# A change to a kernel

A Trainium2 kernel in raw Bass. Each change is traced through the code before it is run; then its result is given, and at the end why.

## The inputs

From the reference program:

~~~python
D_MODEL = 1024
BATCH = 1
SEQ = 512
DEPTH = 1
HEAD_DIM = 64
RWKV_HEADS = 8
RWKV_WIDTH = RWKV_HEADS * HEAD_DIM
DECAY_LORA = 32
AAA_LORA = 32
ATTN_HEADS = 8
ATTN_WIDTH = ATTN_HEADS * HEAD_DIM
MIX_WIDTH = RWKV_WIDTH + ATTN_WIDTH
Q_RANK = 256
KV_RANK = 128
IDX_HEADS = 4
IDX_DIM = 64
TOPK_MAX = 256
Q_BLOCK = 128
NORM_EPS = 1e-6
LN_EPS = 1e-5
GN_EPS = 64e-5
SHIFT_SIZES = [RWKV_WIDTH, RWKV_WIDTH, RWKV_WIDTH, DECAY_LORA, AAA_LORA]
SHIFT_COLS = sum(SHIFT_SIZES)
IN_SIZES = [SHIFT_COLS, RWKV_WIDTH, Q_RANK, KV_RANK, IDX_DIM, IDX_HEADS, ATTN_WIDTH]
IN_COLS = sum(IN_SIZES)
SHIFT_SPLITS = np.cumsum(SHIFT_SIZES)[:-1].tolist()
IN_SPLITS = np.cumsum(IN_SIZES)[:-1].tolist()
D_A = D_MODEL
K_A = 3
D_B = D_MODEL
K_B = 31
N_MEM = 256
N_HEADS = 4
HEAD_DIM_2 = D_MODEL // N_HEADS
D_ATT = N_HEADS * HEAD_DIM_2
N_BRANCH = 3
D_FF = 2816
K_F = 3
EPS = 1e-6
IN_SPLITS_2 = (3 * D_A, 3 * D_A + 2 * D_B, 3 * D_A + 2 * D_B + D_ATT)
_drawn_inputs = setup_inputs
def setup_inputs(seed=0):
    out = dict(first_inputs(seed))
    for name, value in second_inputs(seed + 1).items():
        if name != "x":
            out[name + "_2"] = value
    return out
def setup_inputs(seed=0):
    import zlib
    import numpy as np
    out = dict(_drawn_inputs(seed))
    spreads = {}
    factors = {'k_k': 200.0,
     'gn_b': 5.464,
     'q_norm_g': 4.515,
     'kv_norm_g': 7.221,
     'kidx_g': 4.918,
     'kidx_b': 8.0,
     'norm_mix_g_2': 2.976,
     'norm_mem_g_2': 25.097,
     'b_gate_2': 8.0,
     'conv_b_bias_2': 18.218,
     'ln_b_g_2': 63.256,
     'ln_b_b_2': 64.0,
     'norm_ffn_g_2': 13.893,
     'norm_final_g_2': 22.62,
     'w_up': 2.744,
     'gn_g': 3.164}
    for name, (base, spread) in spreads.items():
        noise = np.random.default_rng([zlib.crc32(name.encode()), seed]).standard_normal(out[name].shape)
        drawn = base * np.exp(spread * noise) if base else spread * noise
        out[name] = __import__('jax').numpy.asarray(drawn.astype(out[name].dtype))
    for name, factor in factors.items():
        out[name] = (out[name] * factor).astype(out[name].dtype)
    return out
~~~

## The kernel

This version passes the check below. Parts that the changes do not touch are left out, as marked.

~~~python
from contextlib import ExitStack
import numpy as np
import concourse.bass as bass
from concourse import mybir
F32 = mybir.dt.float32
F32R = mybir.dt.float32r
ALU = mybir.AluOpType
ACT = mybir.ActivationFunctionType
X_AXIS = mybir.AxisListType.X
P = 128
D = 1024
T = 512
CH = D // P
NT = T // P
HD = 64
NH = 8
NI = NH // 2
MEM = 256
# ... lines 19 to 30 left out
def weight_units():
    units = []
    def add(what, i, pieces, nk=CH, k0=0):
        units.append((what, i, nk, [(at, w, col, n, k0) for at, w, col, n in pieces]))
# ... lines 35 to 38 left out
        for what, col in (("r", C_R), ("k", C_K), ("v", C_V), ("g", C_G)):
            add(what, half, [(0, "w_in", col + 256 * half, 256)])
# ... lines 41 to 51 stand in the diff
        for i in range(4):
            add("pg", i, [(0, "w_in_2", C2_PG + D * branch + 256 * i, 256)])
# ... lines 54 to 59 left out
    for i in range(4):
        add("q2", i, [(0, "w_in_2", C2_Q + 256 * i, 256)])
    add_u(1)
    gated(2, "w_att_out_2")
    for i in range(4):
        add("gb", i, [(0, "w_in_2", C2_GB + 256 * i, 256)])
# ... lines 66 to 78 left out
    return units
# ... lines 80 to 90 left out
MIX_ORDER = [*range(NI, CH), *range(NI)]
def build(nc, dram, out):
    units = weight_units()
    NU = len(units)
    ctx = ExitStack()
    with ctx:
        base = -(-nc.sbuf_base // 32) * 32
        def at(name, offset, shape, dt=F32):
            return nc.alloc_sbuf_tensor_at(name, [P] + shape, dt, offset=base + offset)
        sems = {}
        def sem(name):
            if name not in sems:
                sems[name] = ctx.enter_context(nc.semaphore(name))
            return sems[name]
# ... lines 105 to 108 left out
        op_hi = at("op_hi", 81920, [CH, T], F32R)
# ... lines 110 to 117 left out
        R0 = 133504
# ... lines 119 to 124 left out
        x_scaled = at("x_scaled", R0 + 16384, [NT, D])
        par_rows = at("par_rows", R0 + 32768, [PARAM_TILES, P])
        gain_rows = at("gain_rows", R0 + 36864, [P])
        sq_row = at("sq_row", 67584, [D])
        ar = at("ar", R0, [NI, 2, T])
        bt = at("bt", R0 + 16384, [NI, T])
        kt = at("kt", R0 + 24576, [NI, T])
        vf = at("vf", R0 + 32768, [NI, T])
        gate_r = at("gate_r", R0 + 40960, [NI, T])
        gate_a = at("gate_a", R0 + 49152, [NI, T])
        tok = [[at(f"tok{j}_{s}", R0 + 57344 + 6144 * s + 2048 * j, [T]) for j in range(3)] for s in range(2)]
        lora = at("lora", R0 + 57344, [T])
        prep = [at(f"prep{j}", R0 + 59392 + 2080 * j, [4 * 129 + 4]) for j in range(4)]
        qd = at("qd", R0 + 69632, [2, T])
        ckv = at("ckv", R0 + 73728, [T])
        kidx = at("kidx", R0 + 75776, [T])
# ... lines 141 to 148 left out
        state = at("state", R0 + 77824, [NI, HD])
# ... lines 150 to 164 left out
        rs_gn = at("rs_gn", R0, [NI, T])
        sq_gn = at("sq_gn", R0 + 57344, [NI, T])
        op2_hi = at("op2_hi", R0, [CH, T], F32R)
        op2_lo = at("op2_lo", R0 + 16384, [CH, T], F32R)
        mem_tok = at("mem_tok", 16384, [2, D])
        memT = at("memT", 24576, [CH, MEM])
        sq_mem = at("sq_mem", 32768, [CH, MEM])
        memn = at("memn", R0 + 69632, [CH, MEM])
        memn_hi = at("memn_hi", R0 + 16384, [CH, MEM], F32R)
        memn_lo = at("memn_lo", R0 + 24576, [CH, MEM], F32R)
        sq_g = at("sq_g", R0 + 32768, [CH, T])
        conv_b = at("conv_b", R0 + 32768, [CH, T])
        work = at("work", R0 + 49152, [CH, T])
        sq2 = at("sq2", R0 + 49152, [CH, T])
        merged_hi = at("merged_hi", R0 + 32768, [CH, T], F32R)
        merged_lo = at("merged_lo", R0 + 49152, [CH, T], F32R)
        sq_f = at("sq_f", R0, [CH, T])
        pad_a = at("pad_a", R0 + 73728, [KA - 1 + T])
# ... lines 183 to 192 stand in the diff
        sig_f = [tmp[1], tmp[2]]
        act_hi = at("act_hi", R0, [FC, T], F32R)
        act_lo = at("act_lo", R0 + 45056, [16, T], F32R)
        act_lo2 = at("act_lo2", 65536, [FC - 16, T], F32R)
        sq3 = at("sq3", 81920, [CH, T])
        out_tok = [at(f"out_tok{s}", R0 + 4096 * s, [D]) for s in range(NT)]
# ... lines 199 to 217 left out
        def take(eng, key):
            n = seq[key]
            eng.wait_ge(full[n % BANKS], n // BANKS + 1)
            return ps[n % BANKS]
        def evac(ins, key):
            ins.then_inc(free[seq[key] % BANKS], 1)
# ... lines 224 to 226 left out
        def filled(eng, key):
            n = seq[key]
            eng.wait_ge(full[n % BANKS], n // BANKS + 1)
        raw_count, tot = [], [0, 0]
        for u, (_, _, _, pieces) in enumerate(units):
            tot[u % 2] += 16 * len(pieces)
            raw_count.append(tot[u % 2])
# ... lines 234 to 241 stand in the diff
                j = ("mu_r", "mu_k", "mu_v", "mu_wa").index(name)
# ... lines 243 to 255 left out
        for name, col, src in par_src:
            row, n, a = PARAM_AT[name], src.shape[0], 0
            while a < n:
# ... lines 259 to 265 left out
        def _(pe):
# ... lines 267 to 278 left out
            def transposes(key, blocks, rows=P):
                b = bank(key)
                for j, src in enumerate(blocks):
                    mm = nc.tensor.transpose(b[:, j * P:j * P + rows], src, ident[0:rows, 0:rows])
                done(mm, key)
            def sum_chunks(key, sq, n, width, ready):
                b = bank(key)
                for c in range(n):
                    pe.wait_ge(sem(ready), c + 1)
# ... lines 288 to 290 left out
            def next_unit(what):
                u = unit[0]
                unit[0] += 1
                assert units[u][0] == what, (units[u], what)
# ... lines 295 to 297 left out
            def sum_some(key, sq, first, last):
                b = bank(key) if first == 0 else ps[seq[key] % BANKS]
                for c in range(first, last):
                    pe.wait_ge(sem("sq_" + key), c + 1)
                    mm = nc.tensor.matmul(b[:, :], ones[:, :], sq[:, c, :], start=c == 0, stop=c == CH - 1)
                if last == CH:
                    done(mm, key)
# ... lines 305 to 314 left out
            def plain(t):
                return lambda k, width: t[:, k, 0:width]
            def unit_tiles(what, i, xh, xl, width=T, tiles=2, ready=None, branch=None, order=range(CH)):
                u = next_unit(what)
                keys = [(what, i, m) if branch is None else (what, branch, i, m) for m in range(tiles)]
                if ready is None:
                    for m in range(tiles):
                        b = bank(keys[m])
                        done(tile(b, u, m * P, width, xh, xl), keys[m])
                else:
                    bs = [bank(key) for key in keys]
                    for n, k in enumerate(order):
                        if ready == "xnT":
                            evacuated(pe, ("xnT", k))
                        else:
                            pe.wait_ge(sem(ready), n + 1)
                        for m in range(tiles):
                            mm = tile(bs[m], u, m * P, width, xh, xl, start=n == 0, stop=n == CH - 1, ks=[k])
                            if n == CH - 1:
                                done(mm, keys[m])
                unit_last[u] = keys[-1]
# ... lines 336 to 343 left out
            oh, ol = op_hi, plain(op_lo)
# ... lines 345 to 467 left out
            for c in range(NT):
# ... lines 469 to 516 left out
                for odd in range(2):
                    for i2 in range(2):
                        evacuated(pe, ("gb", c, odd, i2))
                        evacuated(pe, ("gk", c, odd, i2))
                for odd in range(2):
# ... lines 522 to 524 left out
                    b = bank(("scan_x", c, odd))
# ... lines 526 to 530 left out
                    done(mm, ("scan_x", c, odd))
                for odd in range(2):
                    evacuated(pe, ("dinv", c, 6, odd))
                    evacuated(pe, ("scan_x", c, odd))
# ... lines 535 to 565 left out
                done(nc.tensor.matmul(b[:, :], pair_ones[:, :], y_scan[:, i, :], start=True, stop=True), ("gn_mean", i))
            for i in range(NI):
# ... lines 568 to 583 stand in the diff
                for t in range(2):
                    o = b[:, t * 256:t * 256 + 256]
                    for k in range(CH):
                        h, l = memn_hi[:, k, t * P:t * P + P], memn_lo[:, k, t * P:t * P + P]
                        nc.tensor.matmul(o, h, w_hi[u % 2][:, k, :], start=k == 0, stop=False)
                        nc.tensor.matmul(o, h, w_lo[u % 2][:, k, :], start=False, stop=False)
# ... lines 590 to 595 stand in the diff
                for m in range(2):
                    evacuated(pe, ("q2", h, m))
                    evacuated(pe, ("kT", h, m))
                for qt in range(NT):
                    b = bank(("s2", h, qt))
                    for k in range(2):
                        mm = nc.tensor.matmul(b[:, 0:MEM], work[:, 2 * h + k, qt * P:qt * P + P], memK[:, 2 * h + k, :],
                                              start=k == 0, stop=k == 1)
                    done(mm, ("s2", h, qt))
            def mem_probs(h):
                for qt in range(NT):
                    pe.wait_ge(sem("prob2_ready"), NT * h + qt + 1)
                    transposes(("p2T", h, qt), [prob2[qt][:, k * P:k * P + P] for k in range(2)])
            def mem_out(h):
                evacuated(pe, ("vm", h))
                for qt in range(NT):
                    evacuated(pe, ("p2T", h, qt))
                for d in range(2):
                    b = bank(("oc", h, d))
                    for k in range(2):
                        mm = nc.tensor.matmul(b[:, :], memV[:, k, 256 * h + P * d:256 * h + P * d + P], prob2T[:, k, :],
                                              start=k == 0, stop=k == 1)
                    done(mm, ("oc", h, d))
            unit_tiles("q2", 0, oh, ol)
            unit_tiles("q2", 1, oh, ol)
            mem_scores(0)
            unit_tiles("q2", 2, oh, ol)
            mem_probs(0)
            mem_scores(1)
            unit_tiles("q2", 3, oh, ol)
# ... lines 626 to 628 left out
            unit_tiles("u", 1, oh, ol)
# ... lines 630 to 632 left out
            unit_tiles("pg", 0, oh, ol, branch=2)
            mem_out(2)
            mem_probs(3)
            unit_tiles("u", 2, oh, ol)
            mem_out(3)
            def gated(branch):
# ... lines 639 to 642 left out
                for i in range(4):
                    if branch < 2 or i:
                        unit_tiles("pg", i, oh, ol, branch=branch)
                    unit_tiles("y", i, mh, ml, branch=branch, ready=None if i or branch == 2 else f"op2_ready{branch}")
                    if branch == 2 and i:
                        unit_tiles("u", 2 + i, oh, ol)
                    if branch == 0 and i == 1:
                        sum_chunks("ln_mean", conv_b, CH, T, "conv_ready")
                    if branch == 0 and i == 2:
                        sum_chunks("ln_var", sq2, CH, T, "sq_ln")
            gated(2)
            for i in range(4):
                unit_tiles("gb", i, oh, ol)
# ... lines 656 to 668 left out
            for i in range(4):
                bs = None
                for k0 in (0, 8, 16):
# ... lines 672 to 674 left out
                    if i == 0:
                        pe.wait_ge(sem("act_ready"), k0 + units[u][2])
# ... lines 677 to 695 left out
        def slot_used(eng, u):
            key = unit_last[u]
            if key[0] == "down_used":
                eng.wait_ge(sem("down_used"), key[1])
            else:
                filled(eng, key)
        @block.sync
        def _(sp):
# ... lines 704 to 733 left out
            for u in range(first_phase2_unit, NU):
# ... lines 735 to 741 left out
        def _(pool):
# ... lines 743 to 786 left out
            for qt in range(1, NT):
                v = score[:, qt, qt * P:qt * P + P]
# ... lines 789 to 795 stand in the diff
                pool.wait_ge(lo_ready, u)
                nc.gpsimd.tensor_tensor(w_lo[u % 2][:, 0:nk, :], w_raw[u % 2][:, 0:nk, :],
                                        w_hi[u % 2][:, 0:nk, :].bitcast(F32), ALU.subtract).then_inc(lo_ready, 1)
        @block.scalar
        def _(act):
            A = nc.scalar.activation
            split = [0]
            def split_hi(upto):
                while split[0] <= min(upto, NU - 1):
                    u = split[0]
                    split[0] += 1
                    nk = units[u][2]
                    act.wait_ge(w_arrived[u % 2], raw_count[u])
                    if u >= 2:
                        slot_used(act, u - 2)
                    A(w_hi[u % 2][:, 0:nk, :], w_raw[u % 2][:, 0:nk, :], ACT.Copy).then_inc(hi_ready, 1)
            roots = [0]
            def root(t=rs[:, :]):
                roots[0] += 1
                act.wait_ge(sem("var_ready"), roots[0])
                A(t, t, ACT.Sqrt).then_inc(sem("rs_ready"), 1)
# ... lines 817 to 820 left out
            root(rs_x)
            act.wait_ge(sem("rs_ready"), 1)
            for t in range(1, NT, 2):
                A(x_scaled[:, t, :], x_tok[:, t, :], ACT.Copy, scale=rs_x[:, t:t + 1]).then_inc(sem("x_scaled1"), 1)
            split_hi(0)
            evacuated(act, "gain")
            for c in range(CH):
                A(op_hi[:, c, :], take(act, ("xnT", c))[:, :], ACT.Copy, scale=gain[:, c:c + 1]).then_inc(sem("xn_hi"), 1)
# ... lines 829 to 831 left out
            for m in range(2):
                b = take(act, ("qd", 0, m))
                A(prep[m][:, 0:T], b[:, :], ACT.Square).then_inc(sem("sq_q"), 1)
                evac(A(qd[:, m, :], b[:, :], ACT.Copy), ("qd", 0, m))
# ... lines 836 to 838 left out
            evac(A(ckv[:, :], b[:, :], ACT.Copy), ("kvi", 0, 0))
            evac(A(kidx[:, :], take(act, ("kvi", 0, 1))[:, :], ACT.Copy), ("kvi", 0, 1))
            split_hi(3)
            for c in range(CH):
                evac(A(x_res[:, c, :], take(act, ("xT", c))[:, :], ACT.Copy), ("xT", c))
            act.wait_ge(sem("derived"), 1)
            def unshifted(key, dst, col):
                A(dst, take(act, key)[:, :], ACT.Copy, scale=omm[:, col:col + 1]).then_inc(sem("unshifted"), 1)
# ... lines 847 to 850 left out
            root()
            root()
# ... lines 853 to 900 left out
            def attention_start():
                evac(A(wukT[:, :, :], take(act, "wukT")[:, :].rearrange("p (i r) -> p i r", i=NI), ACT.Copy), "wukT")
                for i in range(NI):
                    evac(A(qT[:, i, :], take(act, ("q", i))[:, :], ACT.Copy), ("q", i))
                evac(A(ckv_tok[:, :, :], take(act, "ckv_tok")[:, :].rearrange("p (i r) -> p i r", i=NT), ACT.Copy), "ckv_tok")
# ... lines 906 to 908 left out
            def attention_step(h):
                if h + 2 < NH:
                    absorbed_query(h + 2)
                for q in range(NT):
                    b = take(act, ("pT", h, q))[:, 0:P * (q + 1)].rearrange("p (k t) -> p k t", t=P)
                    evac(A(probT[:, 0:q + 1, q * P:q * P + P], b, ACT.Copy), ("pT", h, q))
                if h + 1 < NH:
                    exps(h + 1)
                evac(A(o_lat[h % 2][:, :], take(act, ("ol", h))[:, :], ACT.Copy), ("ol", h))
            act.wait_ge(sem("relu_used"), 12)
            for i in range(NI):
# ... lines 920 to 923 left out
                if i:
                    filled(act, ("bonus", i - 1))
# ... lines 926 to 936 left out
            for c in range(CH):
                b = take(act, ("memT", c))
                A(sq_mem[:, c, :], b[:, 0:MEM], ACT.Square).then_inc(sem("sq_mem"), 1)
                evac(A(memT[:, c, :], b[:, 0:MEM], ACT.Copy), ("memT", c))
            act.wait_ge(sem("prep_ready"), NI)
            for c in range(NT):
                for j in range(3):
                    evac(A(tok[c % 2][j][:, :], take(act, ("tok", c, j))[:, :], ACT.Copy), ("tok", c, j))
                if c == 0:
                    root()
                    act.wait_ge(sem("memn_scaled"), 1)
                    u = first_phase2_unit
                    split_hi(u + 1)
                for odd in range(2):
                    evac(A(xs_t[odd], take(act, ("scan_x", c, odd))[:, 0:256], ACT.Copy), ("scan_x", c, odd))
                for odd in range(2):
                    evac(A(us_t[odd], take(act, ("scan_u", c, odd))[:, 0:256], ACT.Copy), ("scan_u", c, odd))
                for odd in range(2):
                    rows = slice(HD * odd, HD * odd + HD)
                    b = take(act, ("yT", c, odd))
                    evac(A(y_scan[rows, :, c * P:c * P + P], b[rows, :].rearrange("p (i t) -> p i t", i=NI), ACT.Copy),
                         ("yT", c, odd))
            for i in range(NI):
                evacuated(act, ("gn_mean", i))
# ... lines 961 to 974 stand in the diff
                for c in (2 * i, 2 * i + 1):
                    evacuated(act, ("wout", i, c % 2))
                    A(sq2[:, c, :], x_res[:, c, :], ACT.Square).then_inc(sem("sq_y"), 1)
                    A(sq_g[:, c, :], x_res[:, c, :], ACT.Square, scale=pcol("final_g", c)).then_inc(sem("sq_yg"), 1)
            root()
            root(rs_mix)
# ... lines 981 to 990 stand in the diff
                    evacuated(act, ("u", i - 1, 0))
                evac(A(u_sig, take(act, ("u", i, 1))[:, :], ACT.Sigmoid), ("u", i, 1))
                after_unit()
            def mem_query(i):
                for m in range(2):
                    evac(A(work[:, 2 * i + m, :], take(act, ("q2", i, m))[:, :], ACT.Copy), ("q2", i, m))
                after_unit()
            def mem_exp(h):
                for qt in range(NT):
                    act.wait_ge(sem("max2_ready"), NT * h + qt + 1)
                    if h:
                        filled(act, ("p2T", h - 1, qt))
                    b = take(act, ("s2", h, qt))
                    evac(A(prob2[qt][:, :], b[:, 0:MEM], ACT.Exp, scale=1.0 / 16, bias=negmax[:, qt:qt + 1],
                           accum_out=sums[:, qt:qt + 1]), ("s2", h, qt))
            def gate(branch, i, before):
                for m in range(2):
                    if before is not None:
                        evacuated(act, ("y", *before, m))
                    evac(A(gates[m][:, :], take(act, ("pg", branch, i, m))[:, :], ACT.Sigmoid,
                           bias=pcol("b_gate_2", 8 * branch + 2 * i + m)), ("pg", branch, i, m))
                after_unit()
# ... lines 1013 to 1024 left out
            def gate_steps(branch, before):
                for i in range(4):
# ... lines 1027 to 1030 left out
                    filled(act, ("y", branch, i, 1))
                    after_unit()
# ... lines 1033 to 1036 left out
                    if branch == 0 and i == 1:
                        evacuated(act, "ln_mean")
                        for c in range(CH):
                            A(sq2[:, c, :], conv_b[:, c, :], ACT.Square).then_inc(sem("sq_ln"), 1)
                    if branch == 0 and i == 2:
                        root()
# ... lines 1043 to 1048 left out
            for i in range(4):
                for m in range(2):
                    evac(A(work[:, 2 * i + m, :], take(act, ("gb", i, m))[:, :], ACT.Copy), ("gb", i, m))
                after_unit()
                if i % 2:
                    u_gate(6 + i // 2)
            for i in range(8):
                if i:
                    evacuated(act, ("cv", i - 1, 1))
                evac(A(tmp[0][:, 0:T], take(act, ("cv", i, 0))[:, :], ACT.Copy), ("cv", i, 0))
                filled(act, ("cv", i, 1))
                after_unit()
            gate_steps(0, (2, 3))
            gate_steps(1, (0, 3))
            for i in range(4):
                filled(act, ("wo2", i, 1))
                after_unit()
# ... lines 1066 to 1068 left out
            root()
            for i in range(FC):
                for m in range(2):
                    if i >= 2:
                        act.wait_ge(sem("act_ready"), i - 1)
                    A(conv_f[i % 2][m][:, 0:T], take(act, ("up", i, m))[:, :], ACT.Copy,
                      scale=pcol("conv_ffn_w_2", 4 * FC + FC * m + i)).then_inc(sem("tap_ready"), 1)
                after_unit()
                evacuated(act, ("up", i, 0))
                A(sig_f[i % 2][:, 0:T], conv_f[i % 2][0][:, 0:T], ACT.Sigmoid).then_inc(sem("cg_sig"), 1)
            for i in range(4):
                for n in range(3):
                    slot_used(act, u)
                    after_unit()
# ... lines 1083 to 1085 left out
            root()
            for g in range(2):
                for t in range(0, NT, 2):
                    evac(A(out_tok[t][:, g * T:g * T + T], take(act, ("out", t, g))[:, :], ACT.Copy), ("out", t, g))
        @block.vector
        def _(dve):
            V = nc.vector
            steps = [0]
            def link(ins):
                steps[0] += 1
                ins.then_inc(sem("dve_steps"), 1)
# ... lines 1097 to 1103 stand in the diff
                    dve.wait_ge(hi_ready, u + 1)
                    if u >= 2:
                        slot_used(dve, u - 2)
                    V.tensor_tensor(w_lo[u % 2][:, 0:nk, :], w_raw[u % 2][:, 0:nk, :],
                                    w_hi[u % 2][:, 0:nk, :].bitcast(F32), ALU.subtract).then_inc(lo_ready, 1)
            roots = [0]
            def variance(key, width, scale, eps):
# ... lines 1111 to 1113 left out
                V.reciprocal(rs[:, 0:width], rs[:, 0:width]).then_inc(sem("var_ready"), 1)
                roots[0] += 1
                dve.wait_ge(sem("rs_ready"), roots[0])
            def parts(src, hi, lo, name):
                link(V.tensor_copy(hi, src))
                V.tensor_tensor(lo, src, hi.bitcast(F32), ALU.subtract).then_inc(sem(name), 1)
# ... lines 1120 to 1127 left out
            link(V.tensor_scalar(rs_x, rs_x, 1.0 / D, NORM_EPS, ALU.mult, ALU.add))
            V.reciprocal(rs_x, rs_x).then_inc(sem("var_ready"), 1)
            roots[0] += 1
            evac(V.tensor_copy(gain, take(dve, "gain")[:, 0:CH]), "gain")
            dve.wait_ge(sem("rs_ready"), roots[0])
            for t in range(0, NT, 2):
                V.tensor_scalar(x_scaled[:, t, :], x_tok[:, t, :], rs_x[:, t:t + 1], None, ALU.mult).then_inc(sem("x_scaled0"), 1)
            split_lo(0)
            evacuated(dve, "gain")
            for c in range(CH):
                b = take(dve, ("xnT", c))
                dve.wait_ge(sem("xn_hi"), c + 1)
                evac(V.scalar_tensor_tensor(op_lo[:, c, :], b[:, :], gain[:, c:c + 1], op_hi[:, c, :].bitcast(F32), ALU.mult,
                                            ALU.subtract), ("xnT", c))
            split_lo(1)
# ... lines 1143 to 1148 left out
            filled(dve, ("qd", 0, 1))
            split_lo(2)
            filled(dve, ("kvi", 0, 1))
            split_lo(3)
# ... lines 1153 to 1290 left out
            for i in range(NI):
# ... lines 1292 to 1298 left out
                V.tensor_tensor(cum, cum, mid.unsqueeze(2).to_broadcast([P, NT, P + 1]), ALU.subtract)\
# ... lines 1300 to 1304 left out
                link(V.reciprocal(rs[:, :], rs[:, :]))
# ... lines 1306 to 1329 left out
            for c in range(NT):
                for odd in range(2):
                    hs = slice(NI * odd, NI * odd + NI)
                    for name, dst in (("gb", g_b), ("gk", g_k)):
# ... lines 1334 to 1341 left out
                    evacuated(dve, ("gb", c, odd, 0))
                    evacuated(dve, ("gb", c, odd, 1))
# ... lines 1344 to 1350 left out
                if c == 0:
                    for k in range(CH):
                        evacuated(dve, ("memT", k))
                    variance("ss_mem", MEM, 1.0 / D, EPS2)
                    for k in range(CH):
# ... lines 1356 to 1361 stand in the diff
                        b = take(dve, ("w", c, lev, odd))[:, :].rearrange("p (i t) -> p i t", i=NI)
                        evac(V.tensor_tensor(wprod[:, hs, :], b, mask_lev[:, lev, :].unsqueeze(1).to_broadcast([P, NI, P]), ALU.mult),
                             ("w", c, lev, odd))
                    for odd in range(2):
                        hs = slice(NI * odd, NI * odd + NI)
                        for name, dst in (("dinv", inv), ("dinvT", invT))[0:2 if lev < 6 else 1]:
                            b = take(dve, (name, c, lev, odd))[:, :].rearrange("p (i t) -> p i t", i=NI)
# ... lines 1369 to 1377 stand in the diff
                        b = take(dve, ("p", c, odd))[rows, 0:256].rearrange("p (i d) -> p i d", i=NI)
                        f = dec[rows, :].rearrange("p (i c) -> p i c", i=NI)[:, :, c]
                        evac(V.tensor_tensor(state[rows, :, :], b, f.unsqueeze(2).to_broadcast([HD, NI, HD]), ALU.mult), ("p", c, odd))
            def rwkv_lo(i):
# ... lines 1382 to 1387 stand in the diff
                evac(V.scalar_tensor_tensor(y, b[:, :], -1.0 / HD, y, ALU.mult, ALU.add), ("gn_mean", i))
# ... lines 1389 to 1398 stand in the diff
                dve.wait_ge(sem("mix_hi"), i + 1)
                V.tensor_tensor(op_lo[:, NI + i, :], gate_a[:, i, :], op_hi[:, NI + i, :].bitcast(F32), ALU.subtract)\
                    .then_inc(sem("mix_ready"), 1)
            dve.wait_ge(sem("rs_ready"), roots[0])
            for i in range(NI):
                y = y_scan[:, i, :]
                link(V.scalar_tensor_tensor(y, y, pcol("gn_g", i), rs_gn[:, i, :], ALU.mult, ALU.mult))
                link(V.scalar_tensor_tensor(y, y, pcol("gn_b", i), bonus_v[:, i, :], ALU.add, ALU.add))
                V.tensor_tensor(gate_r[:, i, :], y, gate_r[:, i, :], ALU.mult).then_inc(sem("gn_ready"), 1)
                dve.wait_ge(sem("gn_ready"), i + 1)
                if i:
# ... lines 1410 to 1419 stand in the diff
                    x = x_res[:, 2 * i + m, :]
                    evac(V.tensor_tensor(x, b[:, :], x, ALU.add), (what, i, m))
            link(V.tensor_copy(memn_hi[:, :, :], memn[:, :, :]))
# ... lines 1423 to 1429 stand in the diff
            variance("y", T, 1.0 / D, NORM_EPS)
            evac(V.tensor_tensor(rs_mix, take(dve, "yg")[:, :], rs[:, :], ALU.mult), "yg")
            evacuated(dve, "yg")
            link(V.tensor_tensor(rs_mix, rs_mix, rs[:, :], ALU.mult))
            link(V.tensor_scalar(rs_mix, rs_mix, 1.0 / D, EPS2, ALU.mult, ALU.add))
            V.reciprocal(rs_mix, rs_mix).then_inc(sem("var_ready"), 1)
            roots[0] += 1
            def mix_norm(c):
                x = x_res[:, c, :]
                link(V.scalar_tensor_tensor(x, x, pcol("final_g", c), rs[:, :], ALU.mult, ALU.mult))
                if c == 0:
                    dve.wait_ge(sem("rs_ready"), roots[0])
# ... lines 1442 to 1453 stand in the diff
            def conv_taps(n):
# ... lines 1455 to 1469 left out
            def u_input(i):
# ... lines 1471 to 1473 left out
                b = take(dve, ("u", i, 0))
# ... lines 1475 to 1481 stand in the diff
                        b = take(dve, ("s2", h, n))
                        link(V.tensor_reduce(negmax[:, n:n + 1], b[:, 0:MEM], X_AXIS, ALU.max, negate=True))
                        V.tensor_scalar(negmax[:, n:n + 1], negmax[:, n:n + 1], 1.0 / 16, None, ALU.mult).then_inc(sem("max2_ready"), 1)
                    if n:
                        q = n - 1
                        evacuated(dve, ("s2", h, q))
                        link(V.reciprocal(rsum[:, q:q + 1], sums[:, q:q + 1]))
                        V.tensor_scalar(prob2[q][:, :], prob2[q][:, :], rsum[:, q:q + 1], None, ALU.mult).then_inc(sem("prob2_ready"), 1)
            def mem_probs(h):
                for q in range(NT):
                    b = take(dve, ("p2T", h, q))[:, 0:MEM].rearrange("p (k t) -> p k t", t=P)
                    evac(V.tensor_copy(prob2T[:, :, q * P:q * P + P], b), ("p2T", h, q))
            def mem_out(h):
                for d in range(2):
                    b = take(dve, ("oc", h, d))
                    hi = op2_hi[:, 2 * h + d, :]
# ... lines 1498 to 1517 stand in the diff
            u_input(1)
            mem_out(1)
# ... lines 1520 to 1527 stand in the diff
            u_input(2)
# ... lines 1529 to 1537 stand in the diff
                        evacuated(dve, ("pg", branch, i, m))
                        b = take(dve, ("y", branch, i, m))
# ... lines 1540 to 1542 left out
                        else:
                            evac(V.tensor_tensor(tmp[2][:, 0:T], b[:, :], gates[m][:, :], ALU.mult), ("y", branch, i, m))
                            evacuated(dve, ("y", branch, i, m))
# ... lines 1546 to 1552 stand in the diff
                            u_input(2 + i)
                        conv_taps(8)
                    if branch == 0 and i == 0:
                        conv_taps(KB * CH)
                    if branch == 0 and i == 1:
                        b = take(dve, "ln_mean")
                        for c in range(CH):
                            ins = V.scalar_tensor_tensor(conv_b[:, c, :], b[:, :], -1.0 / D, conv_b[:, c, :], ALU.mult, ALU.add)
                        evac(ins, "ln_mean")
                    if branch == 0 and i == 2:
                        variance("ln_var", T, 1.0 / D, EPS2)
# ... lines 1564 to 1577 left out
            for i in range(4):
                for m in range(2):
# ... lines 1580 to 1594 stand in the diff
                link(V.tensor_tensor(tmp[1][:, 0:T], tmp[1][:, 0:T], work[:, i, :], ALU.mult))
# ... lines 1596 to 1598 left out
            for c in range(CH):
                parts(conv_b[:, c, :], op2_hi[:, c, :], op2_lo[:, c, :], "op2_ready1")
# ... lines 1601 to 1607 stand in the diff
            variance("f", T, 1.0 / D, EPS2)
            normed(x_res, "norm_ffn_g_2", T, op_hi, op_lo, "ffn_ready")
            for i in range(FC):
                for m in range(2):
                    b, y = take(dve, ("up", i, m)), conv_f[i % 2][m]
                    dve.wait_ge(sem("tap_ready"), 2 * i + m + 1)
                    for back in (1, 2):
                        w = pcol("conv_ffn_w_2", 2 * FC * (2 - back) + FC * m + i)
                        ins = V.scalar_tensor_tensor(y[:, back:T], b[:, 0:T - back], w, y[:, back:T], ALU.mult, ALU.add)
# ... lines 1617 to 1624 stand in the diff
                evacuated(dve, ("up", i, 1))
                link(V.tensor_tensor(g, g, y[1][:, 0:T], ALU.mult))
# ... lines 1627 to 1637 stand in the diff
            variance("fin", T, 1.0 / D, EPS2)
# ... lines 1639 to 1644 left out
NAMES = ["x", "norm_g", "w_in", "mu_shift", "w0", "w_up", "a0", "a_up", "k_k", "k_a", "r_k", "gn_g", "gn_b", "q_norm_g",
         "kv_norm_g", "w_uq", "w_uk", "w_uv", "w_qidx", "kidx_g", "kidx_b", "w_out", "final_g", "mem_2", "norm_mix_g_2",
         "norm_mem_g_2", "w_in_2", "b_gate_2", "conv_a_w_2", "w_a_out_2", "conv_b_w_2", "conv_b_bias_2", "ln_b_g_2",
         "ln_b_b_2", "w_b_out_2", "w_kv_2", "w_att_out_2", "w_o_2", "norm_ffn_g_2", "w_up_2", "conv_ffn_w_2", "w_down_2",
         "norm_final_g_2"]
def kernel(**inputs):
# ... lines 1651 to 1658 left out
    out = nc.dram_tensor("out", (1, T, D), F32, kind="ExternalOutput").ap()
# ... lines 1660 to 1662 left out
~~~

## The check

Each version is built for the chip and then run in the instruction-level simulator with its race detector on. The run must end, and the outputs must be finite and agree with the reference within bounds. A version can fail by a data race, a semaphore race, a deadlock, NaN or inf, wrong values, a read of memory that it has not written, or a refusal by the build. The simulator fills memory that was never written with NaN and refuses most reads of bytes that still belong to an earlier tile. The race detector takes semaphore waits and drains, with what follows from them, as order. Queue order serves between TensorE's matmuls and transposes, except in the row-tile case below; on another engine it does not order a compute instruction's write after an earlier compute instruction's read, whatever the distance. It also counts as data races, when nothing orders them, two engines on one PSUM bank and 32-partition quadrant, reads included; two matmuls from different row tiles of one tiling mode into one bank and quadrant; and two Pool instructions in which different Q7 cores both read or both write the same 16 partitions, the cores being counted from each operand's start partition. A wait on an engine's compute instruction covers its earlier compute instructions. Most reads of SBUF or PSUM bytes last written under another tensor's name are refused, padding included.

## Change 1, to the kernel above

~~~diff
--- before.py
+++ after.py
@@ -41,11 +41,11 @@
     for half in range(2):
         add("ga", half, [(0, "w_in", C_GA + 256 * half, 256)])
     for i in range(4):
+        add("vm", i, [(0, "w_kv_2", D + 256 * i, 256)])
+    for i in range(4):
         add("wout", i, [(0, "w_out", 256 * i, 256)])
     for i in range(4):
         add("kT", i, [(0, "w_kv_2", 256 * i, 256)])
-    for i in range(4):
-        add("vm", i, [(0, "w_kv_2", D + 256 * i, 256)])
     def add_u(i):
         add("u", i, [(0, "w_in_2", C2_U + P * i, P), (P, "w_in_2", C2_UG + P * i, P)])
     def gated(branch, w):
@@ -183,10 +183,10 @@
         rs_mix = tmp[2][:, 0:T]
         u_sig = tmp[2][:, 0:T]
         gates = [at(f"gate{m}", R0 + 65536 + 2048 * m, [T]) for m in range(2)]
-        prob2T = at("prob2T", R0 + 69632, [2, T])
-        prob2 = [at(f"prob2_{s}", R0 + 73728 + 1024 * s, [MEM]) for s in range(NT)]
+        prob2T = at("prob2T", 73728, [2, T])
+        prob2 = [at(f"prob2_{s}", 77824 + 1024 * s, [MEM]) for s in range(NT)]
         memK = at("memK", 65536, [CH, MEM])
-        memV = at("memV", 73728, [2, D])
+        memV = at("memV", R0 + 69632, [2, D])
         merged = at("merged", 65536, [CH, T])
         pad_b = [at(f"pad_b{s}", S0 + 2304 * s, [KB - 1 + T]) for s in range(2)]
         conv_f = [[at("conv_f00", S0, [T]), at("conv_f01", S0 + 2048, [T])], [at("conv_f10", S0 + 4096, [T]), tmp[0]]]
@@ -234,8 +234,7 @@
         w_arrived = [sem("w_arrived0"), sem("w_arrived1")]
         hi_ready, lo_ready = sem("w_hi_ready"), sem("w_lo_ready")
         unit_last = {}
-        first_pool_unit = next(n for n, u in enumerate(units) if u[0] == "u")
-        first_phase2_unit = next(n for n, u in enumerate(units) if u[0] == "wout")
+        first_phase2_unit = next(n for n, u in enumerate(units) if u[0] == "vm")
         par_src = []
         for name, n in PARAM_ROWS:
             if name.startswith("mu_"):
@@ -568,16 +567,7 @@
                 pe.wait_ge(sem("gn_sq"), i + 1)
                 b = bank(("gn_var", i))
                 done(nc.tensor.matmul(b[:, :], pair_ones[:, :], sq_gn[:, i, :], start=True, stop=True), ("gn_var", i))
-            for i in range(4):
-                unit_tiles("wout", i, oh, ol, ready=None if i else "mix_ready", order=MIX_ORDER)
-                if i:
-                    sum_some("y", sq2, 2 * i - 2, 2 * i)
-                    sum_some("yg", sq_g, 2 * i - 2, 2 * i)
-            sum_some("y", sq2, CH - 2, CH)
-            sum_some("yg", sq_g, CH - 2, CH)
             pe.wait_ge(sem("memn_ready"), 1)
-            for i in range(4):
-                unit_tiles("kT", i, memn_hi, plain(memn_lo), MEM)
             for i in range(4):
                 u = next_unit("vm")
                 b = bank(("vm", i))
@@ -590,6 +580,15 @@
                         mm = nc.tensor.matmul(o, l, w_hi[u % 2][:, k, :], start=False, stop=k == CH - 1)
                 done(mm, ("vm", i))
                 unit_last[u] = ("vm", i)
+            for i in range(4):
+                unit_tiles("wout", i, oh, ol, ready=None if i else "mix_ready", order=MIX_ORDER)
+                if i:
+                    sum_some("y", sq2, 2 * i - 2, 2 * i)
+                    sum_some("yg", sq_g, 2 * i - 2, 2 * i)
+            sum_some("y", sq2, CH - 2, CH)
+            sum_some("yg", sq_g, CH - 2, CH)
+            for i in range(4):
+                unit_tiles("kT", i, memn_hi, plain(memn_lo), MEM)
             unit_tiles("u", 0, oh, ol, ready="mixn_ready")
             mh, ml = op2_hi, plain(op2_lo)
             def mem_scores(h):
@@ -789,7 +788,8 @@
                 pool.wait_ge(sem("score_ready"), qt)
                 nc.gpsimd.affine_select(out=v, in_=v, compare_op=ALU.is_ge, fill=MASKED, base=0,
                                         pattern=[[-1, P]], channel_multiplier=1).then_inc(sem("causal"), 1)
-            for u in range(first_pool_unit, NU):
+            pool.wait_ge(sem("memn_scaled"), 1)
+            for u in range(first_phase2_unit, NU):
                 nk = units[u][2]
                 pool.wait_ge(hi_ready, u + 1)
                 slot_used(pool, u - 2)
@@ -961,14 +961,27 @@
                 A(sq_gn[:, i, :], y_scan[:, i, :], ACT.Square).then_inc(sem("gn_sq"), 1)
             for i in range(NI):
                 A(op_hi[:, NI + i, :], gate_a[:, i, :], ACT.Copy).then_inc(sem("mix_hi"), 1)
-            root(rs_gn[:, :, :])
             for i in range(NI):
-                act.wait_ge(sem("gn_ready"), i + 1)
-                A(op_hi[:, i, :], gate_r[:, i, :], ACT.Copy).then_inc(sem("mix_hi"), 1)
+                root(rs_gn[:, i, :])
             def after_unit():
                 nonlocal u
                 split_hi(u + 2)
                 u += 1
+            def mem_values(i):
+                b = take(act, ("vm", i))
+                evac(A(memV[:, :, 256 * i:256 * i + 256], b[:, :].rearrange("p (t n) -> p t n", t=2), ACT.Copy), ("vm", i))
+                after_unit()
+            def rwkv_hi(i):
+                act.wait_ge(sem("gn_ready"), i + 1)
+                A(op_hi[:, i, :], gate_r[:, i, :], ACT.Copy).then_inc(sem("mix_hi"), 1)
+            mem_values(0)
+            mem_values(1)
+            mem_values(2)
+            rwkv_hi(0)
+            rwkv_hi(1)
+            mem_values(3)
+            rwkv_hi(2)
+            rwkv_hi(3)
             for i in range(4):
                 filled(act, ("wout", i, 1))
                 after_unit()
@@ -981,10 +994,6 @@
             for i in range(4):
                 for m in range(2):
                     evac(A(memK[:, 2 * i + m, :], take(act, ("kT", i, m))[:, 0:MEM], ACT.Copy), ("kT", i, m))
-                after_unit()
-            for i in range(4):
-                b = take(act, ("vm", i))
-                evac(A(memV[:, :, 256 * i:256 * i + 256], b[:, :].rearrange("p (t n) -> p t n", t=2), ACT.Copy), ("vm", i))
                 after_unit()
             def u_gate(i):
                 if i:
@@ -1097,7 +1106,7 @@
                 dve.wait_ge(sem("dve_steps"), steps[0])
             split = [0]
             def split_lo(upto):
-                while split[0] <= min(upto, first_pool_unit - 1):
+                while split[0] <= min(upto, first_phase2_unit - 1):
                     u = split[0]
                     split[0] += 1
                     nk = units[u][2]
@@ -1356,6 +1365,7 @@
                         ins = V.scalar_tensor_tensor(memn[:, k, :], memT[:, k, :], pcol("norm_mem_g_2", k), rs[:, 0:MEM],
                                                      ALU.mult, ALU.mult)
                     ins.then_inc(sem("memn_scaled"), 1)
+                    dve.wait_ge(sem("memn_scaled"), 1)
                 for lev in range(1, 7):
                     for odd in range(2):
                         hs = slice(NI * odd, NI * odd + NI)
@@ -1369,9 +1379,6 @@
                             if lev > 1:
                                 evacuated(dve, (name, c, lev - 1, odd))
                             evac(V.tensor_tensor(dst[:, hs, :], b, dst[:, hs, :], ALU.add), (name, c, lev, odd))
-                if c == 0:
-                    dve.wait_ge(sem("memn_scaled"), 1)
-                    split_lo(first_phase2_unit + 1)
                 if c < NT - 1:
                     for odd in range(2):
                         rows = slice(HD * odd, HD * odd + HD)
@@ -1382,6 +1389,9 @@
                 dve.wait_ge(sem("mix_hi"), NI + i + 1)
                 V.tensor_tensor(op_lo[:, i, :], gate_r[:, i, :], op_hi[:, i, :].bitcast(F32), ALU.subtract)\
                     .then_inc(sem("mix_ready"), 1)
+            filled(dve, ("scan_x", NT - 1, 0))
+            link(V.tensor_copy(memn_hi[:, :, :], memn[:, :, :]))
+            V.tensor_tensor(memn_lo[:, :, :], memn[:, :, :], memn_hi[:, :, :].bitcast(F32), ALU.subtract).then_inc(sem("memn_ready"), 1)
             for i in range(NI):
                 b = take(dve, ("gn_mean", i))
                 y = y_scan[:, i, :]
@@ -1389,10 +1399,9 @@
             for i in range(NI):
                 b = take(dve, ("gn_var", i))
                 evac(V.tensor_scalar(rs_gn[:, i, :], b[:, :], 1.0 / HD, GN_EPS, ALU.mult, ALU.add), ("gn_var", i))
-            for i in range(NI):
                 evacuated(dve, ("gn_var", i))
-            V.reciprocal(rs_gn[:, :, :], rs_gn[:, :, :]).then_inc(sem("var_ready"), 1)
-            roots[0] += 1
+                V.reciprocal(rs_gn[:, i, :], rs_gn[:, i, :]).then_inc(sem("var_ready"), 1)
+                roots[0] += 1
             for h in range(NH):
                 evacuated(dve, ("o", h))
             for i in range(NI):
@@ -1410,10 +1419,6 @@
                     rwkv_lo(i - 1)
             rwkv_lo(NI - 1)
             u = first_phase2_unit
-            def after_unit():
-                nonlocal u
-                split_lo(u + 2)
-                u += 1
             def residual(what, i):
                 for m in range(2):
                     b = take(dve, (what, i, m))
@@ -1423,7 +1428,6 @@
             V.tensor_tensor(memn_lo[:, :, :], memn[:, :, :], memn_hi[:, :, :].bitcast(F32), ALU.subtract).then_inc(sem("memn_ready"), 1)
             for i in range(4):
                 residual("wout", i)
-                after_unit()
             for i in range(4):
                 for m in range(2):
                     evacuated(dve, ("wout", i, m))
@@ -1442,12 +1446,8 @@
                 normed_chunk(x_res, "norm_mix_g_2", c, T, rs_mix, op_hi, op_lo, "mixn_ready")
             for i in range(4):
                 mix_norm(i)
-                filled(dve, ("kT", i, 1))
-                after_unit()
-            for i in range(4):
-                mix_norm(4 + i)
-                filled(dve, ("vm", i))
-                after_unit()
+            for i in range(4, CH):
+                mix_norm(i)
             for s_ in range(2):
                 link(V.memset(pad_b[s_][:, 0:KB - 1], 0.0))
             taps = [0]
@@ -1475,7 +1475,6 @@
                 if i >= 2:
                     dve.wait_ge(sem("conv_ready"), i - 1)
                 evac(V.tensor_tensor(pad_b[i % 2][:, KB - 1:KB - 1 + T], b[:, :], u_sig, ALU.mult), ("u", i, 0))
-                after_unit()
             def mem_softmax(h):
                 for n in range(NT + 1):
                     if n < NT:
@@ -1498,20 +1497,13 @@
                     link(V.tensor_copy(hi, b[:, :]))
                     ins = V.tensor_tensor(op2_lo[:, 2 * h + d, :], b[:, :], hi.bitcast(F32), ALU.subtract)
                     evac(ins, ("oc", h, d))
-            def after_query(i):
-                filled(dve, ("q2", i, 1))
-                after_unit()
             u_input(0)
             conv_taps(5)
-            after_query(0)
             conv_taps(5)
-            after_query(1)
             mem_softmax(0)
-            after_query(2)
             mem_probs(0)
             mem_softmax(1)
             conv_taps(5)
-            after_query(3)
             mem_out(0)
             mem_probs(1)
             mem_softmax(2)
@@ -1520,8 +1512,6 @@
             mem_probs(2)
             mem_softmax(3)
             conv_taps(6)
-            filled(dve, ("pg", 2, 0, 1))
-            after_unit()
             mem_out(2)
             mem_probs(3)
             conv_taps(10)
@@ -1529,9 +1519,6 @@
             mem_out(3)
             def gate_steps(branch):
                 for i in range(4):
-                    if branch < 2 or i:
-                        filled(dve, ("pg", branch, i, 1))
-                        after_unit()
                     if branch == 0 and i == 3:
                         ln_silu(2, 5)
                     for m in range(2):
@@ -1546,7 +1533,6 @@
                             link(V.tensor_tensor(mg, mg, tmp[2][:, 0:T], ALU.add))
                         if branch == 1:
                             parts(mg, merged_hi[:, 2 * i + m, :], merged_lo[:, 2 * i + m, :], "merged_ready")
-                    after_unit()
                     if branch == 2:
                         conv_taps(10)
                         if i:
@@ -1580,15 +1566,12 @@
                     evacuated(dve, ("y", 2, i, m))
             for i in range(4):
                 conv_taps(10)
-                filled(dve, ("gb", i, 1))
-                after_unit()
                 if i % 2:
                     u_input(6 + i // 2)
             link(V.memset(pad_a[:, 0:KA - 1], 0.0))
             for i in range(8):
                 evacuated(dve, ("cv", i, 0))
                 evac(V.tensor_tensor(pad_a[:, KA - 1:KA - 1 + T], take(dve, ("cv", i, 1))[:, :], tmp[0][:, 0:T], ALU.mult), ("cv", i, 1))
-                after_unit()
                 evacuated(dve, ("cv", i, 1))
                 evacuated(dve, ("gb", i // 2, i % 2))
                 link(conv3(tmp[1][:, 0:T], pad_a, "conv_a_w_2", i, 8))
@@ -1601,7 +1584,6 @@
             gate_steps(1)
             for i in range(4):
                 residual("wo2", i)
-                after_unit()
             for i in range(4):
                 for m in range(2):
                     evacuated(dve, ("wo2", i, m))
@@ -1617,8 +1599,6 @@
                         if back == 1:
                             link(ins)
                     evac(ins, ("up", i, m))
-                    if m == 1:
-                        after_unit()
                 g, y = sig_f[i % 2][:, 0:T], conv_f[i % 2]
                 dve.wait_ge(sem("cg_sig"), i + 1)
                 link(V.tensor_tensor(g, g, y[0][:, 0:T], ALU.mult))
@@ -1627,11 +1607,7 @@
                 lo = act_lo[:, i, :] if i < 16 else act_lo2[:, i - 16, :]
                 parts(g, act_hi[:, i, :], lo, "act_ready")
             for i in range(4):
-                for n in range(2):
-                    slot_used(dve, u)
-                    after_unit()
                 residual("down", i)
-                after_unit()
             for i in range(4):
                 for m in range(2):
                     evacuated(dve, ("down", i, m))
~~~

### Trace

**Step 1. Hunks in order.**
- `weight_units`: the four "vm" units move ahead of "wout".
- Layout: `prob2T` goes to 73728, `prob2` to 77824, `memV` to R0+69632.
- `first_pool_unit` is dropped; `first_phase2_unit` becomes the first "vm".
- PE: the `memn_ready` wait and vm matmuls precede wout; kT follows wout.
- Pool: waits `memn_scaled`, then does w_lo splits from the first vm unit.
- ACT: root per `rs_gn[:, i, :]`; `mem_values` and `rwkv_hi` interleaved; the old vm evacuation is removed.
- DVE `split_lo`: bounded by `first_phase2_unit - 1`; `memn_scaled` wait moved up; the c == 0 split removed.
- DVE: new `memn_hi`/`memn_lo` split after `filled(dve, ("scan_x", NT - 1, 0))`; per-i `rs_gn` reciprocal; `after_unit` and its calls removed.

**Step 2. Unit order.** PE now consumes vm 0..3, wout 0..3, kT 0..3, u 0. `weight_units` adds vm, wout, kT, then `add_u`. `next_unit` asserts the name, and the sequences match.

**Step 3. Weight splitting.** Can Pool and ACT starve each other? ACT does `split_hi(u + 1)` in the c == 0 trip, after `memn_scaled`, so the first two phase 2 units get their hi part. Pool waits `hi_ready` at u+1, `slot_used(pool, u - 2)`, and `lo_ready` at u, which DVE reaches by splitting units up to `first_phase2_unit - 1`. After `mem_values(0)`, `after_unit` calls `split_hi(u + 2)`, whose slot was used by vm 0, already taken. vm 2 then has its weights without any `gn_ready`. `rwkv_hi(0)` comes after `mem_values(2)`, and vm 2 depends on nothing from `rwkv_hi`. No cycle appears in the printed lines; the SP loads are left out.

**Step 4. Root counts.** DVE adds four to `roots[0]` and increments `var_ready` four times; ACT calls `root(rs_gn[:, i, :])` four times. The later `dve.wait_ge(sem("rs_ready"), roots[0])` covers all four. Each reciprocal follows `evacuated(dve, ("gn_var", i))`, which waits for the write of the same slice. This agrees.

**Step 5. The new early split.** `memn_hi` is at R0+16384 with 8192 bytes, over `bt`; `memn_lo` is at R0+24576, over `kt`. The guard is completion of scan_x of chunk 3, odd 0. PE matmuls complete in program order, so reads by PE before that point are done. Whether a later PE line reads `bt` or `kt` stands in lines left out; nothing printed shows one. `memn` itself was written by DVE at c == 0, and the moved `dve.wait_ge(sem("memn_scaled"), 1)` follows that write. The copy is linked before the subtract, and the subtract increments `memn_ready` to 1, which PE waits for.

**Step 6. memV on memn's bytes.** `memn` is R0+69632, [CH, MEM], 8·256·4 = 8192 bytes. `memV` is R0+69632, [2, D], 2·1024·4 = 8192 bytes. They coincide exactly. `mem_values(0)` writes `memV[:, :, 0:256]` after taking ("vm", 0), which PE makes after `memn_ready` ≥ 1. So the early split's reads of `memn` are complete before the overwrite, and that pair is ordered. The question is then whether anything reads `memn` afterwards.

**Step 7. Later readers of memn.** The old split stood after `def residual`:
`link(V.tensor_copy(memn_hi[:, :, :], memn[:, :, :]))`
`V.tensor_tensor(memn_lo[:, :, :], memn[:, :, :], memn_hi[:, :, :].bitcast(F32), ALU.subtract).then_inc(sem("memn_ready"), 1)`
Does the diff remove it? The hunk at -1410 deletes only the `after_unit` function. The hunk at -1423 begins with that subtract as an unchanged context line, and the copy stands between the hunks unaltered. Both instructions stay, so DVE performs the split twice.

**Step 8. When the second split runs.** DVE first executes `rwkv_lo(NI-1)`, with `dve.wait_ge(sem("mix_hi"), NI + i + 1)` = 8 for i = 3. `mix_hi` gets 4 increments from the `gate_a` copies and 4 from `rwkv_hi(0..3)`. The eighth is `rwkv_hi(3)`, which ACT issues after `mem_values(3)`. A wait on an engine's compute instruction covers its earlier compute instructions, so all four 256-column writes of `memV` are complete by then; they cover both rows of 1024, thus all 8192 bytes of `memn`. On every schedule the second `tensor_copy` reads through `memn` bytes last written as `memV`. The check refuses such a read.

**Step 9. Is it also a race?** Against ACT, step 8's wait orders the `memV` writes before the read. Against PE, the vm reads of `memn_hi` precede `mem_values`, hence the second write. The kT reads follow `sum_some("y", ...)`, whose `sq_y` increments follow ACT's `evacuated(act, ("wout", ...))`, met by DVE's `residual`, which comes after the second split. A wait covers earlier DVE instructions, so these are ordered too. `memn_ready` rises to 2 while the PE wait asks for 1; the first increment precedes the second by the whole chain, so only the first meets that wait. If the read were permitted, kT would multiply V-projection values instead of normalised memory, giving wrong `memK`; that comes after the refused read.

**Step 10. Remaining places.** `prob2T` spans 73728 to 77824 and `prob2` 77824 to 81920; `memK` ends at 73728 and `op_hi` begins at 81920, so neither is crossed. `pad_a` at R0+73728 lies inside the new `memV` range, but its memset follows `gate_steps(2)`, after `mem_out(3)` has consumed the products PE made from `memV`. `merged` at 65536 covers the new `prob2T` as it covered the old `memV`; its first writes follow DVE's `mem_out(3)`, which takes the last oc matmuls. The ScalarE copy from PSUM into `memV` in SBUF is a legal operand pair. The DVE waits removed with `filled` served `after_unit`, and Pool now carries `slot_used` itself.

**Step 11. Weighing.** The certain fault is the retained second split, which reads `memn` after `memV` has replaced its bytes. The printed waits order the access, so a race report is unlikely there. Wrong values would only be the consequence if the stale-name read were let through. The forecast is a refused read of bytes belonging to another tensor, at the second `V.tensor_copy(memn_hi...)`.

Verdict before the run: it reads memory that it has not written, or goes out of bounds (chance of passing: 3 in 100).

### Result

The version read memory that it had not written, or went out of bounds.

~~~text
RuntimeError: Attempt to read data for sbuf tensor memn_134 (id: 91) accessed memory that's potentially conflicting with
  - memV_153 (line 99, 
~~~

## Trying a fix

Step 7 already found the fault: change 1 leaves the old split after `def residual` beside its new early copy. The message names `memn_134` and `memV_153`, the pair whose bytes steps 6 and 8 compare; its text breaks off after line 99. The repair tried here drops the second split.

~~~diff
--- before.py
+++ after.py
@@ -1425,6 +1425,4 @@
                     x = x_res[:, 2 * i + m, :]
                     evac(V.tensor_tensor(x, b[:, :], x, ALU.add), (what, i, m))
-            link(V.tensor_copy(memn_hi[:, :, :], memn[:, :, :]))
-            V.tensor_tensor(memn_lo[:, :, :], memn[:, :, :], memn_hi[:, :, :].bitcast(F32), ALU.subtract).then_inc(sem("memn_ready"), 1)
             for i in range(4):
                 residual("wout", i)
~~~

The one remaining split reads `memn` before `memn_ready` reaches 1, and `memV` is written only after PE has waited for that count, so no stale read of `memn` remains. PE asks for 1 only, so the count still suffices, and kT reads the early parts. The risk is a second fault in the later code that the refused read hid: `prob2` and `prob2T` at their new places, or left-out users of those bytes. No printed line shows one. Chance of passing: 80 in 100.

The patched version passed the check.

The pass confirms that one split, the early one, serves both the vm and the kT matmuls, and that the new places of `prob2T` and `prob2` hold in the check; the patched version was not run on a chip. The patch cures the fault: it removes the reader of overwritten bytes and keeps every move of change 1. Dropping the second split is not the only possible repair: a `memV` placed clear of the bytes of `memn` would also remove this refused read (not run). The printed code shows no other place to mend.

## Why change 1 failed

The deciding rule is the check's: most reads of SBUF or PSUM bytes last written under another tensor's name are refused, this `tensor_copy`'s read of `memn` among them. Order between the engines does not lift it, since the printed waits put the overwrite before the read on every schedule.

In the kernel before the change `memV` stood at 73728, clear of `memn`, and the old split was the only one printed.

A chip would be harmed (not run): the code makes the second split overwrite `memn_hi` and `memn_lo` with parts of the V projection, and the kT matmuls, later on PE, would build `memK` from them.

The trace in hindsight. The forecast before the first run was right. Step 8 decided it, by carrying the `mix_hi` wait back through `rwkv_hi(3)` to all four `mem_values`; step 7 had found the old split unaltered in the diff. Recounted, the 8192 bytes of both tensors, the eight `mix_hi` increments and the four roots hold. Step 5 left later readers of `bt` and `kt` to left-out lines, and step 3 the SP loads; the patched version keeps both the early split and the Pool queue, so its pass settles those doubts for the simulator. The consequence in step 9, wrong `memK`, was not run. No second fault showed.

To carry over. When a block is moved earlier and a buffer is placed on the bytes of its source, check whether the old copy of the block still stands, and trace any reader of that source left after the new buffer's first write.
